# A change to a kernel

A Trainium2 kernel in Tile. Each change is traced through the code before it is run; then its result is given, and at the end why.

## The inputs

From the reference program:

~~~python
D_MODEL = 2048
BATCH = 1
SEQ = 512
DEPTH = 1
DEC_BATCH = 8
DEC_SEQ = 8
PAST_LEN = 2048
PAGE_SIZE = 128
N_BRANCH = 4
BRANCH_W = D_MODEL // 2
A_HD = 64
A_HEADS = BRANCH_W // A_HD
A_DECAY_LORA = 64
A_AAA_LORA = 64
B_HD = 64
B_HEADS = BRANCH_W // B_HD
B_KV_HEADS = B_HEADS // 8
WINDOW = 128
ROPE_THETA = 10000.0
C_HEADS = 8
C_V = BRANCH_W // C_HEADS
C_QK = C_V // 2
C_CONV = 4
D_HEADS = 8
D_QK = BRANCH_W // D_HEADS
D_V = BRANCH_W // D_HEADS
CHUNK = 64
LN_EPS = 1e-5
NEG_INF = -1e30
ALPHA = (2 * DEPTH) ** 0.25
BETA = (8 * DEPTH) ** -0.25
A_COLS = 3 * BRANCH_W + A_DECAY_LORA + A_AAA_LORA
B_COLS = (B_HEADS + 2 * B_KV_HEADS) * B_HD
C_CONV_COLS = 2 * C_HEADS * C_QK
C_COLS = C_CONV_COLS + C_HEADS * C_V + 2 * C_HEADS
D_COLS = D_HEADS * (2 * D_QK + D_V)
MIX_COLS = A_COLS + B_COLS + C_COLS + D_COLS
IN_COLS = MIX_COLS + N_BRANCH * BRANCH_W + N_BRANCH * D_MODEL
kernel_name = 'hybrid_rwkv7_swa_mlstm_retention_step'
_first_inputs = setup_inputs
~~~

The reference program's inputs, by name, type and shape:

~~~text
x_prompt: float32 [1, 512, 2048]
x_sample: float32 [8, 8, 2048]
state_rwkv_S: float32 [1, 8, 16, 64, 64]
state_rwkv_shift: float32 [1, 8, 3200]
cache_swa_k: float32 [1, 8, 128, 2, 64]
cache_swa_v: float32 [1, 8, 128, 2, 64]
state_mlstm_C: float32 [1, 8, 8, 64, 128]
state_mlstm_n: float32 [1, 8, 8, 64]
state_mlstm_m: float32 [1, 8, 8]
state_mlstm_conv: float32 [1, 8, 3, 1024]
state_ret_S: float32 [1, 8, 8, 128, 128]
w_in: float32 [1, 2048, 21904]
a_mu: float32 [1, 3200]
a_w0: float32 [1, 1024]
a_w_up: float32 [1, 64, 1024]
a_a0: float32 [1, 1024]
a_a_up: float32 [1, 64, 1024]
a_k_k: float32 [1, 1024]
a_k_a: float32 [1, 1024]
a_r_k: float32 [1, 16, 64]
a_ln_g: float32 [1, 1024]
a_ln_b: float32 [1, 1024]
b_sinks: float32 [1, 16]
c_conv_w: float32 [1, 4, 1024]
c_conv_b: float32 [1, 1024]
c_i_bias: float32 [1, 8]
c_f_bias: float32 [1, 8]
c_ln_g: float32 [1, 1024]
c_ln_b: float32 [1, 1024]
d_ln_g: float32 [1, 1024]
d_ln_b: float32 [1, 1024]
w_branch: float32 [1, 4, 1024, 2048]
w_out: float32 [1, 2048, 2048]
ln_g: float32 [1, 2048]
ln_b: float32 [1, 2048]
~~~

## The kernel

This version passes the check below. Parts that the changes do not touch are left out, as marked.

~~~python
from contextlib import ExitStack
from types import SimpleNamespace
import numpy as np
import concourse.bass as bass
import concourse.tile as tile
from concourse import mybir
from concourse._compat import with_exitstack
FP32 = mybir.dt.float32
F32R = mybir.dt.float32r
ACTF = mybir.ActivationFunctionType
ALU = mybir.AluOpType
AX = mybir.AxisListType
PSUM = bass.MemoryType.PSUM
NOSYNC = mybir.DependencyInfo(mybir.DependencyClass.NoSync, mybir.DependencyReason.DATA)
DRAM = bass.MemoryType.DRAM
P = 128
D = 2048
SEQ = 512
NB = 8
DS = 8
PAST = 2048
T = SEQ + NB * DS
SPL = 288
EPS = 1e-5
NEG = -1e30
# ... lines 26 to 31 stand in the diff
FIRST = {0: ("a_lo", 0), 1: ("a_k0", 0), 4: ("a_lo", 8)}
BEFORE_SEVEN = 4
AFTER_SEVEN = 2
DECAY_C = 0.5 * float(np.exp(-0.5))
OFF_A, OFF_B, OFF_C, OFF_D, OFF_Z, OFF_G = 0, 3200, 4480, 6544, 9616, 13712
def _tile_columns():
    cols, at = [], {}
    def add(name, idx):
        at[name] = len(cols)
        cols.append(np.asarray(idx))
    r = np.arange
    perm_b = np.concatenate([np.concatenate([64 * j + r(64), 512 + 64 * j + r(64)]) for j in range(8)])
    add("a_lo", OFF_A + 3072 + r(128))
    for j in range(8):
        for n, s in enumerate("rkv"):
            add(f"a_{s}{j}", OFF_A + 1024 * n + 128 * j + r(128))
    add("b_k", OFF_B + 1024 + r(128))
    add("b_v", OFF_B + 1152 + r(128))
    for j in range(8):
        add(f"b_q{j}", OFF_B + perm_b[128 * j:128 * j + 128])
    for j in range(4):
        add(f"c_q{j}", OFF_C + 128 * j + r(128))
        add(f"c_k{j}", OFF_C + 512 + 128 * j + r(128))
    for h in range(8):
        add(f"c_v{h}", OFF_C + 1024 + 128 * h + r(128))
        for n, s in enumerate("qkv"):
            add(f"d_{s}{h}", OFF_D + 1024 * n + 128 * h + r(128))
    for i in range(4):
        for j in range(8):
            blk = perm_b[128 * j:128 * j + 128] if i == 1 else 128 * j + r(128)
            add(f"z{i}_{j}", OFF_Z + 1024 * i + blk)
        for c in range(16):
            add(f"g{i}_{c}", OFF_G + 2048 * i + 128 * c + r(128))
    return cols, at, perm_b
SLOT = {n: i for i, n in enumerate([f"c_v{h}" for h in range(8)] + [f"d_{s}{h}" for h in range(8) for s in "vqk"])}
COLS, AT, PERM_B = _tile_columns()
NTILE = len(COLS)
PP, _n = {}, 0
for _name, _k in (("mu", 25), ("w0", 8), ("a0", 8), ("k_k", 8), ("k_a", 8), ("r_k", 8), ("a_g", 8), ("a_b", 8),
                  ("conv_w", 32), ("conv_b", 8), ("c_g", 8), ("c_b", 8), ("d_g", 8), ("d_b", 8),
                  ("sink", 16), ("sink_s", 1), ("gbias", 2)):
# ... lines 73 to 75 left out
def _constants():
# ... lines 77 to 98 left out
    rm[:, SEQ::8] = 0
    c["rm128"] = rm[:8]
    c["cmask"] = np.where(i[:, None] <= i[None], 0, NEG).astype(f)
    c["cmask_s"] = np.where((iu * blk) > 0, 0, NEG).astype(f)
    def rope(d):
        inv = (10000.0 ** (-np.arange(0, d, 2) / d)).astype(f)
        ang = (pos.astype(f)[:, None] * inv[None]).astype(f).astype(np.float64)
        co, si = np.cos(ang).astype(f).T, np.sin(ang).astype(f).T
        n = P // d
        return (np.tile(np.concatenate([co, co]), (n, 1)), np.tile(np.concatenate([-si, si]), (n, 1)))
    c["cos64"], c["sin64"] = rope(64)
    c["cos128"], c["sin128"] = rope(128)
    lg = np.log1p(-np.exp2(-5.0 - np.arange(8.0)))
    rel = (i[None] - i[:, None])[:, None, :]
    sc = 128.0 ** -0.5
    dec = np.where(rel >= 0, np.exp(np.maximum(rel, 0) * lg[None, :, None]), 0) * sc
    c["ddec"] = dec.astype(f).reshape(P, 1024)
    dec64 = dec[:64, :, :64] * blk[:64, None, :]
    c["ddec_s"] = np.concatenate([dec64, dec64]).astype(f).reshape(P, 512)
    c["dq"] = np.tile(np.exp((np.arange(128) + 1.0)[None] * lg[:, None]).astype(f).reshape(1, 1024), (P, 1))
    c["dk"] = (np.exp((127.0 - i)[:, None] * lg[None]) * sc).astype(f)
    c["dk_s"] = (np.exp((7.0 - i % 8)[:, None] * lg[None]) * sc).astype(f)
    cc = np.arange(256)[None]
    c["bmask"] = np.where((cc >= i[:, None]) & (cc <= 128 + i[:, None]), 0, NEG).astype(f)
    tq = (i % 8)[:, None]
    old = np.where(i[None] >= tq, 0, NEG)
    col = np.arange(64)[None, None]
    new = np.where((col // 8 == np.arange(8)[None, :, None]) & (col % 8 <= tq[:, :, None]), 0, NEG)
    c["bmask_s"] = np.concatenate([np.repeat(old[:, None], 8, 1), new], 2).astype(f).reshape(P, 8 * 192)
    c["gam128"] = np.exp(128 * lg)
    c["gam8"] = np.exp(8 * lg)
    return c
HB = 32
NG = 3
NJ = 11
CONST = _constants()
GAM128 = [float(v) for v in CONST.pop("gam128")]
GAM8 = [float(v) for v in CONST.pop("gam8")]
FILL_FIRST = 24
FILL_NORM = 4
FILL_SQUARES = 1
# ... lines 140 to 146 stand in the diff
FILL_VALUES = 3
FILL_OUT = 9
ROWS_BEFORE = 18
ROWS_STORE = 2
ROWS_LOAD = 8
ROWS_AFTER = 12
ROWS_JOIN = 2
def shift_mix(S, pool, ps, col, out, result):
    V, act, tt, stt = S.V, S.act, S.tt, S.stt
    pa = pool.tile([P, 1 + SEQ + 72], FP32, tag="pa", name="pa", bufs=2)
    sv = pa[:, 1 + SEQ:].rearrange("p (b t) -> p b t", b=8)
    V.memset(pa[:, 0:1], 0.0)
    V.tensor_copy(out=sv[:, :, 0], in_=S.shift[:, col])
    act(pa[:, 1:1 + SEQ].rearrange("p (a b) -> p a b", a=2), ps[:, :, 0:256])
    act(sv[:, :, 1:9], ps[:, 1, 256:320].rearrange("p (b t) -> p b t", b=8))
    V.tensor_copy(out=S.oshift[:, col, 0:1], in_=pa[:, SEQ:SEQ + 1])
    V.tensor_copy(out=S.oshift[:, col, 1:9], in_=sv[:, :, 8])
    os = out[:, SEQ:].rearrange("p (b t) -> p b t", b=8)
    yield
    tt(out[:, 0:SEQ], pa[:, 0:SEQ], pa[:, 1:1 + SEQ], ALU.subtract)
    tt(os, sv[:, :, 0:8], sv[:, :, 1:9], ALU.subtract)
    yield
    mu = S.par("mu", col)
    stt(out[:, 0:SEQ], out[:, 0:SEQ], mu, pa[:, 1:1 + SEQ], ALU.mult, ALU.add)
    stt(os, os, mu, sv[:, :, 1:9], ALU.mult, ALU.add)
    return result
def branch_a(S):
    with S.tc.tile_pool(name="bra", bufs=1) as pool:
        a = RwkvBranch(S, pool)
        a.prepare(0)
        a.triangle(0)
        a.ask(1, "kr")
        S.pump(FILL_FIRST)
        a.grams(0)
        for j in range(8):
            if j < 7:
                a.prepare(j + 1)
                a.triangle(j + 1)
            if j < 6:
                a.ask(j + 2, "kr")
# ... lines 187 to 189 left out
        S.nc.sync.dma_start(out=S.O["o_shift"], in_=S.oshift)
class RwkvBranch:
# ... lines 192 to 195 left out
    def __init__(self, S, pool):
        self.S, self.pool = S, pool
# ... lines 198 to 200 left out
        S.shift = pool.tile([P, 25, 8], FP32, name="shift")
        nc.sync.dma_start(out=S.shift, in_=S.I["s_shift"])
        S.oshift = pool.tile([P, 25, 9], FP32, name="oshift")
# ... lines 204 to 215 left out
        for h in range(2):
            r = self.HALF[h]
            S.G.tensor_copy(out=self.Z[r, :, h, self.SLOT_I[h]],
                            in_=S.ident[r, r].unsqueeze(1).to_broadcast([64, 9, 64]))
# ... lines 220 to 230 left out
        S = self.S
# ... lines 232 to 243 left out
    def prepare(self, j):
        S, pool, nc = self.S, self.pool, self.S.nc
        V, G, act, tt, stt, mm, tr, pm = S.V, S.G, S.act, S.tt, S.stt, S.mm, S.tr, S.pm
# ... lines 247 to 250 left out
        V.tensor_scalar(out=kk, in0=k, scalar1=S.par("k_k", j), scalar2=None, op0=ALU.mult)
        act(sq, kk, ACTF.Square)
        S.pump(FILL_SQUARES)
        ps = pm()
# ... lines 255 to 274 left out
        V.tensor_tensor_scan(out=cum, data0=self.rm, data1=s1, initial=0.0, op0=ALU.mult, op1=ALU.add)
# ... lines 276 to 284 left out
        for dst, n, c0, c1 in ((nb, P, 0, 4), (nb4, 64, 4, 5)):
            m = 2 * (c1 - c0)
            V.tensor_copy(out=dst[0:n].rearrange("p (h d) -> p h d", h=m),
                          in_=nr[0:n, 2 * c0:2 * c1].unsqueeze(2).to_broadcast([n, m, 64]))
        S.pump(FILL_NORM)
        for c0, c1 in ((0, 4), (4, 5)):
            ps = pm()
            for c in range(c0, c1):
                src, n = (nb[:, c * P:c * P + P], P) if c < 4 else (nb4[0:64], 64)
                tr(ps[:, (c - c0) * P:(c - c0) * P + n], src, S.ident[0:n, 0:n])
# ... lines 295 to 298 left out
        stt(t2, ta, 1.0, kk, ALU.add, ALU.mult)
        tt(kk, kk, s1)
        V.tensor_scalar(out=ta, in0=ta, scalar1=-1.0, scalar2=S.pph[:, 16 + j:17 + j], op0=ALU.add, op1=ALU.mult)
        stt(k, ta, 1.0, k, ALU.add, ALU.mult)
# ... lines 303 to 324 left out
    def invert(self, TT, mu, tu, tmp, m12):
        S, n = self.S, 36 * NG
        act, mm, tr, pm, V = S.act, S.mm, S.tr, S.pm, S.V
        for _ in range(ROWS_BEFORE):
            yield 1
        for i in range(HB - 1):
            a = min(i // NG + 1, NJ)
            w = HB - 1 - i
            S.tt(tmp[0:n, 0:a, 0:w], tu[0:n, 0:a, i:i + 1].to_broadcast([n, a, w]),
                 mu[0:n, i, i + 1:HB].unsqueeze(1).to_broadcast([n, a, w]), eng=S.G)
            S.tt(tu[0:n, 0:a, i + 1:HB], tu[0:n, 0:a, i + 1:HB], tmp[0:n, 0:a, 0:w], ALU.subtract, eng=S.G)
            yield 1
        for _ in range(ROWS_STORE):
            yield 1
        td = S.dpool.tile([36, NJ, NG, HB], FP32, tag="td", name="td", bufs=2)
        S.paced(S.nc.sync.dma_start(out=td.rearrange("c a g t -> g c a t"), in_=tu[0:n]))
        for _ in range(ROWS_LOAD):
# ... lines 342 to 347 left out
        for _ in range(ROWS_AFTER):
# ... lines 349 to 360 left out
        for _ in range(ROWS_JOIN):
            yield 1
        ps = [pm() for _ in range(2)]
# ... lines 364 to 366 left out
        two = lambda x: x.rearrange("p c t -> p (c t)")
        act(two(g[down[0]]), ps[0][down[0], 0:9 * HB], scale=-1.0)
        V.tensor_scalar(out=two(g[down[1]]), in0=ps[1][down[1], 0:9 * HB], scalar1=-1.0, scalar2=None, op0=ALU.mult)
        for _ in range(ROWS_JOIN):
            yield 1
        ps = [pm() for _ in range(2)]
# ... lines 373 to 381 left out
        for _ in range(ROWS_JOIN):
            yield 1
    def triangle(self, j):
        S, nc, st = self.S, self.S.nc, self.st[j]
        V, act, tt, mm, pm = S.V, S.act, S.tt, S.mm, S.pm
# ... lines 387 to 389 left out
        for c0, n in ((0, 8), (8, 1)):
            S.pump(FILL_PRODUCTS if c0 == 0 else 1)
            ps = [pm() for _ in range(2)]
# ... lines 393 to 398 left out
            for h in range(2):
                rs = self.HALF[h]
                tt(m1[rs, c0:c0 + n], ps[h][rs, 0:64 * n].rearrange("p (c t) -> p c t", c=n),
                   mk[rs].unsqueeze(1).to_broadcast([64, n, 64]))
# ... lines 403 to 415 left out
        nc.sync.dma_start(out=mu[0:36 * NG].rearrange("p a b -> p (a b)"),
                          in_=m1d.unsqueeze(0).broadcast_to([NG, 36, HB * HB]))
        S.side.append(self.invert(self.TT[j % 2], mu, tu, tmp, m12))
    def grams(self, j):
        S, nc, st = self.S, self.S.nc, self.st[j]
        V, G, act, tt, stt, mm, tr, pm = S.V, S.G, S.act, S.tt, S.stt, S.mm, S.tr, S.pm
# ... lines 422 to 432 left out
        for c0, n in ((0, 4), (4, 4), (8, 1)):
            S.pump(2)
            grams = [pm() for _ in range(2)]
            for c in range(n):
                for h in range(2):
                    rs = self.HALF[h]
                    kr = Z[rs, c0 + c, h, 0::2] if h == 0 else Z[rs, c0 + c, h, 0:2]
                    mm(grams[h][:, c * P:c * P + P], bk[rs, c0 + c].rearrange("p a b -> p (a b)"), kr)
            for h in range(2):
# ... lines 442 to 445 left out
                b1 = lambda x: x.unsqueeze(1).to_broadcast([64, n, 64])
                if n > 1:
                    tt(BN[rs, c0:c0 + n, 1 - self.SLOT_B[h]], pv[rs, :, 1], b1(mk[rs, 2]))
                    dst = Z[ri, c0:c0 + n, h, 0::2] if h == 0 else Z[ri, c0:c0 + n, h, 0:2]
                    tt(dst, pv[ri], mk[ri, 1:3].unsqueeze(1).to_broadcast([64, n, 2, 64]))
# ... lines 451 to 491 left out
    def recur(self, j):
        S, nc, st = self.S, self.S.nc, self.st.pop(j)
        V, G, act, tt, stt, mm, tr, pm = S.V, S.G, S.act, S.tt, S.stt, S.mm, S.tr, S.pm
# ... lines 495 to 498 left out
        e8 = S.eye8.rearrange("p (a b) -> p a b", a=8).unsqueeze(3).to_broadcast([P, 8, 8, 8])
        for s in range(2):
            G.tensor_tensor(out=krm[:, :, s].rearrange("p b (a t) -> p b a t", a=8),
                            in0=st["krs"][:, s].rearrange("p (a t) -> p a t", a=8).unsqueeze(1).to_broadcast([P, 8, 8, 8]),
                            in1=e8, op=ALU.mult)
        yt = self.tile("e0", (9, 64))
        two = lambda x: x.rearrange("p a b -> p (a b)")
# ... lines 506 to 511 left out
        for c in range(8):
# ... lines 513 to 525 left out
            for h in range(2):
                rs, ri = self.HALF[h], self.HALF[1 - h]
                cs = slice(64 * h, 64 * h + 64)
                V.tensor_scalar(out=SV[rs, c + 1, h], in0=py[rs, cs], scalar1=dl[rs, c:c + 1], scalar2=None, op0=ALU.mult)
# ... lines 530 to 544 left out
        mr = S.mrow.unsqueeze(2)
        tt(exp[:, 0], pu[:, 0:64].unsqueeze(1).to_broadcast([P, 8, 64]), mr.to_broadcast([P, 8, 64]))
        for h in range(2):
            ri = self.HALF[1 - h]
            G.tensor_tensor(out=exp[ri, 1], in0=self.Vb[ri, h].unsqueeze(1).to_broadcast([64, 8, 64]),
                            in1=mr[ri].to_broadcast([64, 8, 64]), op=ALU.mult)
# ... lines 551 to 555 left out
        ps = pm()
# ... lines 557 to 562 left out
        tt(so, so, dl[:, 8:16].unsqueeze(2).to_broadcast([P, 8, 64]))
# ... lines 564 to 570 left out
        tt(yt, yt, mv[:, :, 0:1].to_broadcast([P, 9, 64]), ALU.subtract)
        y = self.tile("e2")
        g, b = S.par("a_g", j), S.par("a_b", j)
        for c0, n in ((0, 4), (4, 4), (8, 1)):
            for h in range(2):
                ri = self.HALF[1 - h]
                tt(self.Yn[ri, 0:n, 64 * h:64 * h + 64], yt[ri, c0:c0 + n],
                   rs_[ri, c0:c0 + n].unsqueeze(2).to_broadcast([64, n, 64]))
# ... lines 579 to 589 left out
def branch_b(S):
    nc, V, mm, tr, act, tt, stt, pm = S.nc, S.V, S.mm, S.tr, S.act, S.tt, S.stt, S.pm
    with S.tc.tile_pool(name="brb", bufs=1) as pool:
        cos, sin = S.const(pool, "cos64"), S.const(pool, "sin64")
        mask = S.const(pool, "bmask")
# ... lines 595 to 598 left out
        nc.sync.dma_start(out=cv, in_=S.I["s_cv"])
        nc.sync.dma_start(out=S.O["o_ck"], in_=S.I["s_ck2"][:, DS:P])
        nc.sync.dma_start(out=S.O["o_cv"], in_=S.I["s_cv2"][:, DS:P])
        def values(ps):
            vc = pool.tile([P, T], FP32, name="bvc")
            act(S.two(vc), S.flat(ps))
            return vc
        def ask(j):
            if j < 8:
                S.ask(f"b_q{j}", lambda ps: rope(S, pool, ps, cos, sin, 32, "bqr", 3))
        S.ask("b_k", lambda ps: rope(S, pool, ps, cos, sin, 32, "bkr"))
        S.ask("b_v", values)
        ask(0)
        ask(1)
        kr = S.need("b_k")
        nc.sync.dma_start(out=S.O["o_kn"], in_=kr)
        vc = S.need("b_v")
        nc.sync.dma_start(out=S.O["o_vn"], in_=vc)
        vt = pool.tile([P, 4, P], FP32, name="bvt")
        vts = pool.tile([64, P], FP32, name="bvts")
        S.pump(2)
        p1, p2 = pm(), pm()
        for c in range(4):
            tr(p1[:, c * P:c * P + P], vc[:, c * P:c * P + P], S.ident)
        tr(p2[0:64, 0:P], vc[:, SEQ:], S.ident)
        act(vt, p1.rearrange("p (c d) -> p c d", c=4))
        act(vts, p2[0:64, 0:P])
        qs = pool.tile([P, 8, 64], FP32, name="bqs")
        kh, kl = pool.tile([P, SEQ], F32R, name="bkh"), pool.tile([P, SEQ], F32R, name="bkl")
        S.split(kh, kl, kr[:, 0:SEQ])
        def scores(j):
            qr = S.need(f"b_q{j}")
            if j == 0:
                S.pump(12)
            ask(j + 2)
            V.tensor_copy(out=qs[:, j], in_=qr[:, SEQ:])
            qh = pool.tile([P, SEQ], F32R, tag="bqh", name="bqh", bufs=2)
            ql = pool.tile([P, SEQ], F32R, tag="bql", name="bql", bufs=2)
            S.split(qh, ql, qr[:, 0:SEQ])
            sink = S.pp[:, PP["sink"]:PP["sink"] + 16].rearrange("p (e j) -> p e j", e=2)[:, :, j]
            s = pool.tile([P, 4, 2, 256], FP32, tag="bs", name="bs", bufs=2)
# ... lines 640 to 657 stand in the diff
            tt(nm, nm, sk, ALU.max)
            V.tensor_scalar(out=nm, in0=nm, scalar1=-1.0, scalar2=None, op0=ALU.mult)
            den = pool.tile([P, 4, 2], FP32, tag="bden", name="bden", bufs=2)
            sm = pool.tile([P, 4, 2], FP32, tag="bsm", name="bsm", bufs=2)
            for n in range(4):
                for e in range(2):
                    act(s[:, n, e], s[:, n, e], ACTF.Exp, bias=nm[:, n, e:e + 1], accum_out=sm[:, n, e:e + 1])
            tt(den, sk, nm, ALU.add)
            act(den, den, ACTF.Exp)
            tt(den, den, sm, ALU.add)
            V.reciprocal(out=den, in_=den)
            for e in range(2):
                tt(s[:, :, e], s[:, :, e], den[:, :, e:e + 1].to_broadcast([P, 4, 256]), eng=S.G)
            return s
# ... lines 672 to 680 stand in the diff
                    act(pt[:, e, half, n0:4], ps[:, n0 * P:512].rearrange("p (n q) -> p n q", q=P))
            S.pump(4)
            ps = pm()
            for n in range(4):
                for e in range(2):
                    rs = slice(64 * e, 64 * e + 64)
                    cs = slice(n * P, n * P + P)
                    if n:
                        mm(ps[rs, cs], vt[:, n - 1, rs], pt[:, e, 0, n], stop=False)
                    mm(ps[rs, cs], vt[:, n, rs], pt[:, e, 1, n], start=(n == 0))
            y = pool.tile([P, SEQ], FP32, tag="by", name="by", bufs=2)
            act(y, ps)
            nc.sync.dma_start(out=S.yd[1, :, j, 0:SEQ], in_=y)
        before = scores(0)
        S.pump(13)
        for j in range(8):
            after = scores(j + 1) if j < 7 else None
            S.pump(8 if j < 7 else 13)
            outputs(j, before)
            before = after
        s = pool.tile([P, 4, 2, 256], FP32, tag="bs", name="bss", bufs=2).rearrange("p a b c -> p (a b c)")
        s = s[:, 0:8 * 192].rearrange("p (b k) -> p b k", b=8)
        for b in range(8):
            S.pump(1)
            for e in range(2):
                rs = slice(64 * e, 64 * e + 64)
                ps = pm()
                q = pool.tile([P, 8, 8], FP32, tag="bqb", name="bqb", bufs=4)
                V.tensor_copy(out=q[rs], in_=qs[rs, :, b * 8:b * 8 + 8])
                q = q[rs].rearrange("p j t -> p (j t)")
                mm(ps[rs, 0:P], q, ck[rs, b])
                mm(ps[rs, P:192], q, kr[rs, SEQ:])
                stt(s[rs, b], ps[rs, 0:192], 0.125, mask_s[rs, b], ALU.mult, ALU.add)
        nm = pool.tile([P, 8], FP32, name="bnms")
        V.tensor_reduce(out=nm, in_=s, op=ALU.max, axis=AX.X)
        sink = S.par("sink_s")
        V.tensor_scalar(out=nm, in0=nm, scalar1=sink, scalar2=-1.0, op0=ALU.max, op1=ALU.mult)
        den = pool.tile([P, 8], FP32, name="bdens")
        sm = pool.tile([P, 8], FP32, name="bsms")
        for b in range(8):
# ... lines 721 to 724 left out
        tt(s, s, den.unsqueeze(2).to_broadcast([P, 8, 192]))
# ... lines 726 to 736 left out
        ps = pm()
# ... lines 738 to 745 left out
def gate_rows(S, pool, dpool):
    nc, V, A, act, tt, stt, mm, pm = S.nc, S.V, S.A, S.act, S.tt, S.stt, S.mm, S.pm
# ... lines 748 to 771 left out
    V.tensor_tensor_scan(out=F, data0=rm, data1=lf, initial=0.0, op0=ALU.mult, op1=ALU.add)
# ... lines 773 to 790 left out
    tt(samp(sc), samp(fm), m0.unsqueeze(2).to_broadcast([n, 8, 8]), ALU.add)
    tt(samp(wj), samp(lm), samp(fm)[:, :, 7:8].to_broadcast([n, 8, 8]), ALU.add)
# ... lines 793 to 815 left out
    with S.tc.tile_pool(name="brc0", bufs=1) as pool0:
        with S.tc.tile_pool(name="gates", bufs=1) as gp:
# ... lines 818 to 820 left out
def branch_c_heads(S, fmd, scd, cols):
    nc, V, mm, act, tt, stt, pm = S.nc, S.V, S.mm, S.act, S.tt, S.stt, S.pm
    with S.tc.tile_pool(name="brc", bufs=1, reuse_waits="tile") as pool:
# ... lines 824 to 826 left out
        def conv(j, ps):
# ... lines 828 to 838 left out
            for n in range(4):
                yield
                wn = w[:, n * 8 + j:n * 8 + j + 1]
                if n == 0:
                    V.tensor_scalar(out=c[:, 0:SEQ], in0=e[:, 0:SEQ], scalar1=wn, scalar2=b, op0=ALU.mult, op1=ALU.add)
                    V.tensor_scalar(out=cs, in0=es[:, :, 0:8], scalar1=wn, scalar2=b, op0=ALU.mult, op1=ALU.add)
                else:
                    stt(c[:, 0:SEQ], e[:, n:n + SEQ], wn, c[:, 0:SEQ], ALU.mult, ALU.add)
                    stt(cs, es[:, :, n:n + 8], wn, cs, ALU.mult, ALU.add)
# ... lines 848 to 850 left out
            stt(c, th, 1.0, c, ALU.add, ALU.mult)
            return c
        values = {}
        def ask(j):
            S.ask(f"c_q{j}", lambda ps: conv(j, ps), 256)
            S.ask(f"c_k{j}", lambda ps: conv(4 + j, ps), 256)
            values[j] = [pool.tile([P, T], FP32, tag="vc", name="vc", bufs=4) for _ in range(2)]
            for e in range(2):
                nc.sync.dma_start(out=values[j][e], in_=S.vd[SLOT[f"c_v{2 * j + e}"]])
        ask(0)
        for j in range(4):
# ... lines 862 to 874 left out
            vt = pool.tile([P, 5, 2, 129], FP32, tag="vt", name="vt", bufs=2)
            V.memset(vt[:, :, :, P:P + 1], 1.0)
            V.memset(vt[64:P, 4], 0.0)
            for e in range(2):
# ... lines 879 to 883 left out
                act(vt[:, 0:4, e, 0:P], p1.rearrange("p (c d) -> p c d", c=4))
                act(vt[0:64, 4, e, 0:P], p2[0:64, 0:P])
            kt = pool.tile([P, 5, P], FP32, tag="kt", name="kt", bufs=2)
            p1, p2 = pm(), pm()
            for c in range(4):
                S.tr(p1[:, c * P:c * P + P], k2[:, c * P:c * P + P], S.ident)
            S.tr(p2[0:64, 0:P], k2[:, SEQ:], S.ident)
            wj = cols[:, :, 32 + 2 * j:34 + 2 * j]
            for c in range(5):
                n = P if c < 4 else 64
                src = p1[:, c * P:c * P + P] if c < 4 else p2[0:64, 0:P]
                stt(kt[0:n, c].rearrange("p (e d) -> p e d", e=2), src.rearrange("p (e d) -> p e d", e=2), 0.0625,
                    wj[0:n, c].unsqueeze(2).to_broadcast([n, 2, 64]))
            cn0 = pool.tile([P, 8, 129], FP32, tag="scn", name="scn", bufs=1)
            nc.sync.dma_start(out=cn0, in_=S.I["s_cn"][j])
            qm = pool.tile([P, 8, 64], FP32, tag="qm", name="qm", bufs=1)
            tt(qm.rearrange("p b (a t) -> p b a t", a=8),
               qd[:, SEQ:].rearrange("p (a t) -> p a t", a=8).unsqueeze(1).to_broadcast([P, 8, 8, 8]),
               eye8.unsqueeze(3).to_broadcast([P, 8, 8, 8]))
            km = pool.tile([64, 8, P], FP32, tag="km", name="km", bufs=1)
            tt(km, kt[0:64, 4].unsqueeze(1).to_broadcast([64, 8, P]), S.mrow[0:64].unsqueeze(2).to_broadcast([64, 8, P]))
            cn = {}
            for c in range(3):
                cn[c] = pool.tile([P, 129], FP32, tag=f"cn{c}", name="cn", bufs=1)
            cn[3] = pool.tile([P, 129], FP32, tag="cn3", name="cn", bufs=2)
            for e in range(2):
                h = 2 * j + e
                rs = slice(64 * e, 64 * e + 64)
                wt = pool.tile([P, 5, P], FP32, tag="wt", name="wt", bufs=2)
                at = pool.tile([P, 5, P], FP32, tag="at", name="at", bufs=2)
                o = pool.tile([P, 5, 129], FP32, tag="o", name="o", bufs=2)
                p1 = pm()
                for c in range(4):
                    cs = slice(c * P, c * P + P)
                    mm(p1[:, cs], k2[rs, cs], q2[rs, cs])
                    stt(wt[:, c], fmb[:, e, cs], cols[:, c, h:h + 1], cm, ALU.add, ALU.add)
                p2 = pm()
                mm(p2[0:64, 0:64], k2[rs, SEQ:], q2[rs, SEQ:])
                stt(wt[0:64, 4, 0:64], fmb[0:64, e, SEQ:], cols[0:64, 4, h:h + 1], cms[0:64], ALU.add, ALU.add)
                act(wt[:, 0:4], wt[:, 0:4], ACTF.Exp)
                act(wt[0:64, 4, 0:64], wt[0:64, 4, 0:64], ACTF.Exp)
                stt(at[:, 0:4], p1.rearrange("p (c t) -> p c t", c=4), 1.0 / 32, wt[:, 0:4])
                stt(at[0:64, 4, 0:64], p2[0:64, 0:64], 1.0 / 32, wt[0:64, 4, 0:64])
                V.memset(at[64:P, 4, 0:64], 0.0)
                S.pump(2)
                ps = [pm() for _ in range(2)]
                for c in range(4):
                    pst = ps[c // 3][rs, 129 * (c % 3):129 * (c % 3) + 129]
                    mm(pst, kt[:, c, rs], vt[:, c, e])
                    if c:
                        stt(cn[c][rs], cn[c - 1][rs], scb[rs, c * P + P - 1:c * P + P], pst, ALU.mult, ALU.add)
                    else:
                        V.tensor_copy(out=cn[c][rs], in_=pst)
                S.pump(5)
                ps = [pm() for _ in range(2)]
                for c in range(4):
                    cs = slice(c * P, c * P + P)
                    po = ps[c // 3][:, 129 * (c % 3):129 * (c % 3) + 129]
                    mm(po, at[:, c], vt[:, c, e], stop=(c == 0))
                    if c:
                        mm(po, qd[rs, cs], cn[c - 1][rs], start=False)
                act(o[:, 0:3], ps[0][:, 0:387].rearrange("p (c v) -> p c v", c=3))
                act(o[:, 3], ps[1][:, 0:129])
                S.pump(2)
                po = pm()
                mm(po[0:64, 0:129], at[:, 4, 0:64], vt[:, 4, e], stop=False)
                for b in range(8):
                    mm(po[0:64, 0:129], qm[rs, b], cn0[rs, b], start=False, stop=(b == 7))
                act(o[0:64, 4], po[0:64, 0:129])
                V.memset(o[64:P, 4, P:129], 1.0)
                den = pool.tile([P, 5], FP32, tag="den", name="den", bufs=2)
                d = o[:, :, P]
                V.tensor_scalar(out=den, in0=d, scalar1=-1.0, scalar2=None, op0=ALU.mult)
                tt(den, den, d, ALU.max)
                tt(den, den, cols[:, :, 64 + h], ALU.max)
                V.reciprocal(out=den, in_=den)
                head_out(S, pool, o, 2, h, "c", den)
            scl = scb[:, SEQ:].rearrange("p (b t) -> p b t", b=8)[:, :, 7:8]
            tt(cn0, cn0, scl.to_broadcast([P, 8, 129]))
            for b0 in range(0, 8, 2):
                pst = pm()
                for b in range(b0, b0 + 2):
                    for e in range(2):
                        rs = slice(64 * e, 64 * e + 64)
                        mm(pst[rs, (b - b0) * 129:(b - b0) * 129 + 129], km[:, b, rs], vt[0:64, 4, e])
                cv = cn0[:, b0:b0 + 2]
                tt(cv, cv, pst[:, 0:258].rearrange("p (b v) -> p b v", b=2), ALU.add)
            nc.sync.dma_start(out=S.O["o_cn"][j], in_=cn0)
            nc.sync.dma_start(out=S.O["p_cn"][j], in_=cn[3])
        nc.sync.dma_start(out=S.O["o_conv"], in_=convo)
def rope(S, pool, ps, cos, sin, half, name, bufs=2):
    nc = S.nc
    x = pool.tile([P, T], FP32, tag="rx", name="rx", bufs=2)
    S.act(S.two(x), S.flat(ps))
    sw = pool.tile([P, T], FP32, tag="rsw", name="rsw", bufs=2)
    for p0 in range(0, P, 2 * half):
        nc.sync.dma_start(out=sw[p0:p0 + half], in_=x[p0 + half:p0 + 2 * half])
        nc.sync.dma_start(out=sw[p0 + half:p0 + 2 * half], in_=x[p0:p0 + half])
    r = pool.tile([P, T], FP32, tag=name, name=name, bufs=bufs)
    yield
    S.tt(r, x, cos)
    yield
    yield
    yield
    S.tt(sw, sw, sin, eng=S.G)
# ... lines 989 to 995 stand in the diff
    sw = pool.tile([P, T], FP32, tag="rsw", name="rsw", bufs=2)
# ... lines 997 to 1003 stand in the diff
    yield
    S.tt(sw, sw, sin)
    yield
    S.tt(r, r, sw, ALU.add)
    return r
def branch_d(S):
    nc, V, mm, act, tt, stt, pm = S.nc, S.V, S.mm, S.act, S.tt, S.stt, S.pm
    with S.tc.tile_pool(name="brd", bufs=1) as pool:
        cos, sin = S.const(pool, "cos128"), S.const(pool, "sin128")
        eye8 = S.eye8.rearrange("p (a b) -> p a b", a=8)
# ... lines 1014 to 1020 stand in the diff
        ddec = S.const(pool, "ddec").rearrange("p (h t) -> p h t", h=8)
        ddec_s = S.const(pool, "ddec_s").rearrange("p (h t) -> p h t", h=8)
        dq = S.const(pool, "dq").rearrange("p (h t) -> p h t", h=8)
        dk, dk_s = S.const(pool, "dk"), S.const(pool, "dk_s")
        for h in range(8):
# ... lines 1026 to 1032 stand in the diff
            tt(qd[:, SEQ:].rearrange("p (c t) -> p c t", c=8), qr[:, SEQ:].rearrange("p (c t) -> p c t", c=8),
               dq[:, h, 0:8].unsqueeze(1).to_broadcast([P, 8, 8]))
            kt = pool.tile([P, 5, P], FP32, tag="kt", name="kt", bufs=2)
            vt = pool.tile([P, 5, P], FP32, tag="vt", name="vt", bufs=2)
            for src, dst, key in ((kr, kt, True), (vc, vt, False)):
                p1 = pm()
                for c in range(4):
                    S.tr(p1[:, c * P:c * P + P], src[:, c * P:c * P + P], S.ident)
                p2 = pm()
                S.tr(p2[0:64, 0:P], src[:, SEQ:], S.ident)
                if key:
                    act(dst[:, 0:4], p1.rearrange("p (c d) -> p c d", c=4), scale=dk[:, h:h + 1])
                    act(dst[0:64, 4], p2[0:64, 0:P], scale=dk_s[0:64, h:h + 1])
                else:
                    act(dst[:, 0:4], p1.rearrange("p (c d) -> p c d", c=4))
                    act(dst[0:64, 4], p2[0:64, 0:P])
            S.pump(1)
            at = pool.tile([P, 4, P], FP32, tag="at", name="at", bufs=2)
            p1 = pm()
            for c in range(4):
                cs = slice(c * P, c * P + P)
                mm(p1[:, cs], kr[:, cs], qr[:, cs])
            tt(at, p1.rearrange("p (c t) -> p c t", c=4), ddec[:, h].unsqueeze(1).to_broadcast([P, 4, P]))
            ats = pool.tile([64, 64], FP32, tag="ats", name="ats", bufs=2)
            p2 = pm()
            mm(p2[0:64, 0:64], kr[:, SEQ:], qr[:, SEQ:])
            tt(ats, p2[0:64, 0:64], ddec_s[0:64, h])
            S.pump(2)
            pst = pm()
            for c in range(4):
                mm(pst[:, c * P:c * P + P], kt[:, c], vt[:, c])
            st = pool.tile([P, 4, P], FP32, tag="dst", name="dst", bufs=2)
            V.tensor_copy(out=st[:, 0], in_=pst[:, 0:P])
            for c in range(1, 4):
                stt(st[:, c], st[:, c - 1], GAM128[h], pst[:, c * P:c * P + P], ALU.mult, ALU.add)
            S.pump(4)
            o = pool.tile([P, 5, P], FP32, tag="o", name="o", bufs=2)
            po = pm()
            for c in range(4):
                cs = slice(c * P, c * P + P)
                mm(po[:, cs], at[:, c], vt[:, c], stop=(c == 0))
# ... lines 1074 to 1082 left out
            tt(qm.rearrange("p b (a t) -> p b a t", a=8),
               qd[:, SEQ:].rearrange("p (a t) -> p a t", a=8).unsqueeze(1).to_broadcast([P, 8, 8, 8]),
               eye8.unsqueeze(3).to_broadcast([P, 8, 8, 8]))
            po = pm()
            mm(po[0:64, 0:P], ats, vt[0:64, 4], stop=False)
# ... lines 1088 to 1091 left out
            tt(km, kt[0:64, 4].unsqueeze(1).to_broadcast([64, 8, P]), S.mrow[0:64].unsqueeze(2).to_broadcast([64, 8, P]))
            for b4 in range(2):
                pst = pm()
                for b in range(4):
                    mm(pst[:, b * P:b * P + P], km[:, b4 * 4 + b], vt[0:64, 4])
                sv = s0[:, b4 * 4:b4 * 4 + 4]
                stt(sv, sv, GAM8[h], pst.rearrange("p (b v) -> p b v", b=4), ALU.mult, ALU.add)
            nc.sync.dma_start(out=S.O["o_ret"][h], in_=s0)
            head_out(S, pool, o, 3, h, "d")
def head_out(S, pool, o, i, h, which, den=None):
    nc, V, act, pm = S.nc, S.V, S.act, S.pm
# ... lines 1103 to 1119 left out
    for c in range(5):
        n = P if c < 4 else 64
        V.tensor_scalar(out=o[0:n, c, 0:P], in0=o[0:n, c, 0:P], scalar1=mv[0:n, c, 0:1], scalar2=r[0:n, c:c + 1],
                        op0=ALU.subtract, op1=ALU.mult)
# ... lines 1124 to 1133 left out
def input_forms(S, pool, keep, seven, t1):
    act, tt = S.act, S.tt
    for k in range(8):
        x = pool.tile([P, 2, T], FP32, tag="xs2", name="xs2")
        S.paced(S.nc.sync.dma_start(out=x, in_=S.I["xT"][:, k::8]))
        for _ in range(5):
# ... lines 1140 to 1153 left out
class Seven:
    def __init__(self, S, seven, t1, spool, evpool, jobs):
        self.S, self.seven, self.t1, self.spool, self.ev = S, seven, t1, spool, evpool
        self.units, self.before, self.after, self.ready = [], {}, {}, {}
# ... lines 1158 to 1169 left out
    def form(self, name, k):
        S, f = self.S, self.seven
# ... lines 1172 to 1174 left out
        k, half = {"B11": (k, 0), "T1": (k, 1), "B21": (8 + k, 0), "B22": (8 + k, 1)}[name]
        ts = slice(half * SPL, half * SPL + SPL)
        return S.xh[k][:, ts], S.xl[k][:, ts]
    def first_form(self, q):
        S = self.S
# ... lines 1180 to 1183 left out
    def load(self, s, key, name, half, pool, tag, bufs):
        def f():
            s[key] = pool.tile([P, 8, P], FP32, tag=tag, name=tag, bufs=bufs)
            self.S.nc.sync.dma_start(out=s[key], in_=self.S.I["wi"][AT[name]][:, 8 * half:8 * half + 8])
        return f
    def bank(self, s, which):
        S = self.S
# ... lines 1191 to 1198 left out
    def close(self, s, key, name, parts):
        def f():
            S = self.S
            out = s[key] = S.zpool.tile([P, T], FP32, tag="zs", name="zs", bufs=2)
            for t0, t1, src in parts():
                if name in SLOT:
                    S.act(out[:, t0:t1], src)
                    continue
                S.act(out[:, t0:t1], src, ACTF.Tanh, scale=0.5)
                if name[0] == "z":
                    S.stt(out[:, t0:t1], out[:, t0:t1], 1.0, src, ALU.add, ALU.mult)
        return f
    def store(self, s, key, name):
        def f():
            S = self.S
            if name in SLOT:
                out = S.vd[SLOT[name]]
            else:
                i, j = (int(v) for v in name[1:].split("_"))
# ... lines 1218 to 1220 left out
    def pair(self, na, nb):
        S, s, u = self.S, {}, len(self.units)
        at, before, after = self.at, self.before, self.after
# ... lines 1224 to 1227 left out
        def add(u0, out, a, b, op, new=False):
# ... lines 1229 to 1237 left out
        for src, b, which, first, last in (("A11", "B11", "X", 1, 0), ("A12", "B21", "Z", 1, 1),
# ... lines 1239 to 1241 left out
            for g in range(2):
                self.units.append((s, src, g, [(which, b, first and g == 0, last and g == 1)]))
# ... lines 1244 to 1246 left out
        def result(key, half, which, other):
            def f():
                if key not in s:
                    s[key] = self.ev.tile([P, 2, SPL], FP32, tag=key, name=key, bufs=1)
                S.tt(s[key][:, half], self.bank(s, which), s[other], ALU.add)
# ... lines 1252 to 1259 left out
    def single(self, name):
        S, s, u = self.S, {}, len(self.units)
        at, before, after = self.at, self.before, self.after
        at(before, u - 5, self.load(s, "A11", name, 0, S.wpool, "raw", 3))
        at(before, u - 4, self.load(s, "A12", name, 1, S.wpool, "raw", 3))
        for src, both in (("A11", (("X", "B11"), ("W", "T1"))), ("A12", (("W", "B22"), ("X", "B21")))):
            for g in range(2):
                self.units.append((s, src, g, [(w, b, src == "A11" and g == 0, src == "A12" and g == 1) for w, b in both]))
# ... lines 1268 to 1274 left out
    def split(self, u):
        if 0 <= u < len(self.units):
            s, src, g, _ = self.units[u]
            self.ready[u] = self.S.split_weights(s[src][:, 4 * g:4 * g + 4])
# ... lines 1279 to 1286 left out
    def run(self, stop):
        S = self.S
        while self.pos < stop:
# ... lines 1290 to 1292 left out
            s, src, g, outs = self.units[u]
# ... lines 1294 to 1310 left out
def hybrid_kernel(ctx: ExitStack, tc: tile.TileContext, I, O):
    nc = tc.nc
    PE = nc.tensor
# ... lines 1314 to 1339 left out
    dpool = ctx.enter_context(tc.tile_pool(name="dram", bufs=1, space=DRAM))
# ... lines 1341 to 1346 left out
    def pm(name="pm"):
        return psm.tile([P, 512], FP32, tag="pm", name=name)
    def stt(out, in0, scalar, in1, op0=ALU.mult, op1=ALU.mult):
        V.scalar_tensor_tensor(out=out, in0=in0, scalar=scalar, in1=in1, op0=op0, op1=op1)
    def tt(out, in0, in1, op=ALU.mult, eng=None):
# ... lines 1352 to 1355 left out
        PE.matmul(out=out, lhsT=lhsT, rhs=rhs, start=start, stop=stop)
    ordered = InOrder(PE)
    def mm(out, lhsT, rhs, start=True, stop=True, **k):
        ordered.matmul(out=out, lhsT=lhsT, rhs=rhs, start=start, stop=stop, **k)
# ... lines 1360 to 1363 left out
    def split(hi, lo, src, scale=None):
        if scale is None:
            act(hi, src)
            tt(lo, src, hi.bitcast(FP32), ALU.subtract)
        else:
            act(hi, src, scale=scale)
            stt(lo, src, scale, hi.bitcast(FP32), ALU.mult, ALU.subtract)
    early = {}
    def load_early(name, k0):
        raw = wpool.tile([P, 8, P], FP32, tag="raw", name="raw", bufs=3)
        nc.sync.dma_start(out=raw, in_=I["wi"][AT[name]][:, k0:k0 + 8])
        early[AT[name], k0] = raw
# ... lines 1376 to 1395 left out
    def split_weights(src):
        wh = wpool.tile([P, 4, P], F32R, tag="wh", name="wh", bufs=3)
        wl = wpool.tile([P, 4, P], F32R, tag="wl", name="wl", bufs=3)
        a = nc.scalar.activation(out=wh, in_=src, func=ACTF.Copy)
        b = nc.vector.tensor_tensor(out=wl, in0=src, in1=wh.bitcast(FP32), op=ALU.subtract)
        A.mark, V.mark = a.ins.name, b.ins.name
        return wh, wl
    def dense_steps(src, nk, hi, lo, spl=SPL, order=False, first=None):
        parts = ((0, 0, spl), (1, spl, T))
        raws, groups = {}, {}
        def prepare(g):
            if g in groups or g >= nk // 4:
                return
            if g % 2 == 0:
                raw = early.pop((first, 4 * g), None)
                if raw is None:
                    raw = wpool.tile([P, 8, P], FP32, tag="raw", name="raw", bufs=3)
                    nc.sync.dma_start(out=raw, in_=src[:, 4 * g:4 * g + 8])
# ... lines 1414 to 1417 left out
        ps = psd.tile([P, 2, 512], FP32, tag="d", name="psd")
# ... lines 1419 to 1428 left out
    def dense(src, nk, hi, lo, spl=SPL):
        for ps in dense_steps(src, nk, hi, lo, spl):
            pass
        return ps
    def gate_steps():
        yield None
        ps = psd.tile([P, 2, 512], FP32, tag="d", name="psd")
        for k0 in range(0, 16, 8):
            raw = wpool.tile([P, 8, P], FP32, tag="raw", name="raw", bufs=3)
            nc.sync.dma_start(out=raw, in_=I["wg"][:, k0:k0 + 8])
            for q in range(0, 8, 4):
# ... lines 1440 to 1444 left out
                for k in range(4):
                    kk = k0 + q + k
# ... lines 1447 to 1456 left out
    def later(name, steps):
        if step_finish(name, steps):
            finishing.append((name, steps))
    def step_finish(name, steps):
        try:
            next(steps)
# ... lines 1463 to 1472 left out
    def start():
        if asked or work:
            name, finish, spl = (asked or work).pop(0)
            if name in branch_steps:
                steps = branch_steps.pop(name)
            elif name == "c_g":
                steps = gate_steps()
            else:
                steps = dense_steps(I["wi"][AT[name]], 16, xh, xl, spl, True, AT[name])
            next(steps)
            current.append([name, finish, steps, 8 if name[0] == "w" else 16])
    def pump(n):
        for _ in range(n):
            finishing[:] = [f for f in finishing if step_finish(*f)]
            if side and next(side[0], None) is None:
                side.pop(0)
            if not current:
                start()
            if not current:
                return
            c = current[0]
            ps = next(c[2])
            c[3] -= 1
            if c[3] == AHEAD and len(current) == 1:
                start()
            if c[3] == 0:
                for _ in c[2]:
                    pass
                current.pop(0)
                end(c[0], c[1], ps)
    def duet():
        jobs = [asked.pop(0) for _ in range(2)]
        steps = [dense_steps(I["wi"][AT[j[0]]], 16, xh, xl, j[2], True, AT[j[0]]) for j in jobs]
        for q in steps:
            next(q)
        for both in zip(*steps):
            pass
        for job, ps in zip(jobs, both):
# ... lines 1511 to 1530 left out
    V.tensor_scalar(out=pph[:, 0:16], in0=pp[:, PP["w0"]:PP["w0"] + 16], scalar1=0.5, scalar2=None, op0=ALU.mult)
    V.tensor_scalar(out=pph[:, 16:24], in0=pp[:, PP["k_a"]:PP["k_a"] + 8], scalar1=0.5, scalar2=None, op0=ALU.mult)
# ... lines 1533 to 1539 left out
    def finish_z(i, j):
        def f(ps):
            zs = zpool.tile([P, T], FP32, tag="zs", name="zs", bufs=2)
            act(two(zs), flat(ps), ACTF.Tanh, scale=0.5)
            stt(two(zs), two(zs), 1.0, flat(ps), ALU.add, ALU.mult)
            for _ in range(STORE):
# ... lines 1546 to 1548 left out
    def finish_g(i, j):
        def f(ps):
            gs = zpool.tile([P, T], FP32, tag="zs", name="zs", bufs=2)
            act(two(gs), flat(ps), ACTF.Tanh, scale=0.5)
            for _ in range(STORE):
# ... lines 1554 to 1556 left out
    vd = dpool.tile([len(SLOT), P, T], FP32, name="vd")
    def finish_v(n):
        def f(ps):
            vs = zpool.tile([P, T], FP32, tag="zs", name="vs", bufs=2)
            act(two(vs), flat(ps))
            for _ in range(STORE):
                yield
            paced(nc.sync.dma_start(out=vd[n], in_=vs))
        return f
    work = [(f"{b}_v{h}", finish_v(SLOT[f"{b}_v{h}"]), SPL) for b in "cd" for h in range(8)]
    work += [(f"z{i}_{j}", finish_z(i, j), SPL) for i in range(4) for j in range(8)]
    work += [(f"g{i}_{c}", finish_g(i, c), SPL) for i in ORDER for c in range(16)]
# ... lines 1569 to 1575 left out
    S = SimpleNamespace(**{k: v for k, v in locals().items() if k != "ctx"})
# ... lines 1577 to 1584 left out
    rest = [(f"d_{name}{h}",) for h in range(8) for name in "qk"] + work[BEFORE_SEVEN:]
# ... lines 1586 to 1600 left out
    p2 = ctx.enter_context(tc.tile_pool(name="p2", bufs=1, reuse_waits="tile"))
    y0ctx = ctx.enter_context(ExitStack())
    y0 = y0ctx.enter_context(tc.tile_pool(name="y0", bufs=1, reuse_waits="tile"))
    ys = [([], []) for _ in range(4)]
# ... lines 1605 to 1618 left out
    def wb_steps(n, c):
        steps = dense_steps(I["wb"][ORDER[n], c], 8, *ys[n], SPL, True)
        next(steps)
# ... lines 1622 to 1628 left out
        yield from steps
    def finish_wb(n, c):
        def f(pb):
            th = gates.pop((n, c))
            if n == 0:
                stt(two(merged[c]), two(th), 1.0, flat(pb), ALU.add, ALU.mult)
            else:
                stt(two(th), two(th), 1.0, flat(pb), ALU.add, ALU.mult)
                tt(merged[c], merged[c], th, ALU.add)
            if n == 3:
# ... lines 1639 to 1641 left out
                for dst, t0, t1 in ((lo[:, 0:SEQ], 0, SEQ), (h[:, T:], SEQ, T)):
                    stt(dst, merged[c][:, t0:t1], 0.5, h[:, t0:t1].bitcast(FP32), ALU.mult, ALU.subtract)
# ... lines 1644 to 1661 left out
    work = [(f"w{n}_{c}", finish_wb(n, c), SPL) for n in range(4) for c in range(16)]
    branch_steps.update((f"w{n}_{c}", wb_steps(n, c)) for n in range(4) for c in range(16))
# ... lines 1664 to 1682 left out
    for c in range(4):
        cs = slice(c * 512, c * 512 + 512)
        pieces = []
        for k0 in range(0, 16, 2):
            raw = wpool.tile([P, 8, P], FP32, tag="raw", name="raw", bufs=3)
            nc.sync.dma_start(out=raw.rearrange("p (a b) c -> p a (b c)", a=2), in_=I["wo"][c, :, k0:k0 + 2])
            for q in range(2):
                if k0 + q < 12:
                    wh = w3.tile([P, 512], F32R, tag=f"w3h{k0 + q}", name="w3h")
                    wl = w3.tile([P, 512], F32R, tag=f"w3l{k0 + q}", name="w3l")
                elif k0 + q == 12:
# ... lines 1694 to 1710 left out
        for m, (t0, n) in enumerate(toks):
# ... lines 1712 to 1721 left out
            stt(r[:, cs], r[:, cs], ALPHA, ps[0:n], ALU.mult, ALU.add)
# ... lines 1723 to 1731 left out
            rs = p3.tile([P, 2], FP32, tag="rs", name="rs", bufs=2)[0:n]
# ... lines 1733 to 1738 left out
            for i in (3, 0, 1, 2):
# ... lines 1740 to 1745 left out
                else:
                    stt(r[:, hs], r[:, hs], mv[:, 0:1], g, ALU.subtract, ALU.mult)
                    stt(r[:, hs], r[:, hs], rs[:, 1:2], b, ALU.mult, ALU.add)
# ... lines 1749 to 1779 left out
    for at, c in ((0, gi), (32, gf), (64, gi), (96, gf)):
# ... lines 1781 to 1832 left out
def kernel(**inputs):
# ... lines 1834 to 1839 left out
    outs = {k: nc.dram_tensor("out_" + k, s, FP32, kind="ExternalOutput").ap() for k, s in OUTS.items()}
# ... lines 1841 to 1844 left out
~~~

## The check

Each version is built for the chip and then run in the instruction-level simulator with its race detector on. The run must end, and the outputs must be finite and agree with the reference within bounds. A version can fail by a data race, a semaphore race, a deadlock, NaN or inf, wrong values, a read of memory that it has not written, or a refusal by the build. The simulator fills memory that was never written with NaN and refuses most reads of bytes that still belong to an earlier tile. Tile gives a tile its slot at its first write; tiles of one tag take their slots in the order in which the code first writes them, while other ready work may be reordered; a deadlock over slots is found when the kernel is built.

## Change 1, to the kernel above

~~~diff
--- before.py
+++ after.py
@@ -26,6 +26,7 @@
 ALPHA = 2.0 ** 0.25
 ORDER = (0, 1, 2, 3)
 LOADED = 5
+LOADED_FIRST = 24
 BESIDE = 3
 AHEAD = 1
 STORE = 6
@@ -140,7 +141,6 @@
 FILL_SCAN = 4
 FILL_DECAY = 5
 FILL_BONUS = 10
-FILL_TABLES = 22
 FILL_HEAD = dict(c=10, d=7)
 FILL_PRODUCTS = 6
 FILL_TOKENS = 2
@@ -640,18 +640,20 @@
             V.memset(s[:, 0, :, 0:P], NEG)
             for n in range(4):
                 k0 = 0 if n else P
-                S.pump(1)
+                if n % 2 == 0:
+                    S.pump(2)
+                ps = pm().rearrange("p (e k) -> p e k", e=2)
                 for e in range(2):
                     rs = slice(64 * e, 64 * e + 64)
-                    ps = pm()
                     qc, kc = slice(n * P, n * P + P), slice(n * P - P + k0, n * P + P)
                     if n:
-                        mm(ps[:, 0:256], qh[rs, qc], kh[rs, kc], stop=False)
-                        mm(ps[:, 0:256], qh[rs, qc], kl[rs, kc], start=False, stop=False)
-                        mm(ps[:, 0:256], ql[rs, qc], kh[rs, kc], start=False)
+                        mm(ps[:, e], qh[rs, qc], kh[rs, kc], stop=False)
+                        mm(ps[:, e], qh[rs, qc], kl[rs, kc], start=False, stop=False)
+                        mm(ps[:, e], ql[rs, qc], kh[rs, kc], start=False)
                     else:
-                        mm(ps[:, k0:256], qr[rs, qc], kr[rs, kc])
-                    stt(s[:, n, e, k0:256], ps[:, k0:256], 0.125, mask[:, k0:256], ALU.mult, ALU.add)
+                        mm(ps[:, e, k0:256], qr[rs, qc], kr[rs, kc])
+                stt(s[:, n, :, k0:256], ps[:, :, k0:256], 0.125,
+                    mask[:, k0:256].unsqueeze(1).to_broadcast([P, 2, 256 - k0]), ALU.mult, ALU.add)
             nm = pool.tile([P, 4, 2], FP32, tag="bnm", name="bnm", bufs=2)
             V.tensor_reduce(out=nm, in_=s, op=ALU.max, axis=AX.X)
             sk = sink.unsqueeze(1).to_broadcast([P, 4, 2])
@@ -672,9 +674,9 @@
         def outputs(j, s):
             pt = pool.tile([P, 2, 2, 4, P], FP32, tag="bpt", name="bpt", bufs=2)
             for e in range(2):
+                S.pump(2)
                 for half in range(2):
                     n0 = 1 - half
-                    S.pump(1)
                     ps = pm()
                     for n in range(n0, 4):
                         tr(ps[:, n * P:n * P + P], s[:, n, e, half * P:half * P + P], S.ident)
@@ -989,7 +991,7 @@
     yield
     S.tt(r, r, sw, ALU.add)
     return r
-def rope_rows(S, pool, src, cos, sin, half, name):
+def rope_rows(S, pool, src, cos, sin, half, name, steps):
     nc = S.nc
     x = pool.tile([P, T], FP32, tag="rx", name="rx", bufs=2)
     nc.sync.dma_start(out=x, in_=src)
@@ -997,7 +999,7 @@
     for p0 in range(0, P, 2 * half):
         nc.sync.dma_start(out=sw[p0:p0 + half], in_=src[p0 + half:p0 + 2 * half])
         nc.sync.dma_start(out=sw[p0 + half:p0 + 2 * half], in_=src[p0:p0 + half])
-    for _ in range(LOADED):
+    for _ in range(steps):
         yield
     r = pool.tile([P, T], FP32, tag=name, name=name, bufs=2)
     S.tt(r, x, cos)
@@ -1014,7 +1016,8 @@
         vcs = {}
         def ask(h):
             for n, name in enumerate("qk"):
-                S.later(f"d_{name}{h}", rope_rows(S, pool, S.vd[SLOT[f"d_{name}{h}"]], cos, sin, 64, name + "r"))
+                S.later(f"d_{name}{h}", rope_rows(S, pool, S.vd[SLOT[f"d_{name}{h}"]], cos, sin, 64, name + "r",
+                                               LOADED if h else LOADED_FIRST))
             vcs[h] = pool.tile([P, T], FP32, tag="vc", name="vc", bufs=2)
             nc.sync.dma_start(out=vcs[h], in_=S.vd[SLOT[f"d_v{h}"]])
         ask(0)
@@ -1026,7 +1029,7 @@
             qr, kr, vc = S.need(f"d_q{h}"), S.need(f"d_k{h}"), vcs.pop(h)
             if h < 7:
                 ask(h + 1)
-            S.pump(6 if h else FILL_TABLES)
+            S.pump(6)
             qd = pool.tile([P, T], FP32, tag="qd", name="qd", bufs=2)
             tt(qd[:, 0:SEQ].rearrange("p (c t) -> p c t", c=4), qr[:, 0:SEQ].rearrange("p (c t) -> p c t", c=4),
                dq[:, h].unsqueeze(1).to_broadcast([P, 4, P]))
~~~

### Trace

1. Hunks in order.
 - H1: adds constant `LOADED_FIRST = 24`.
 - H2: deletes `FILL_TABLES`.
 - H3, `scores`: pumps twice with 2 instead of four times with 1. One `pm()` per `n`, viewed `[P, 2, 256]`, now serves both heads `e`. One `stt` of `[P, 2, 256 - k0]` replaces two. It touches PSUM tag "pm", tile "bs" and `mask`.
 - H4, `outputs`: one `S.pump(2)` per `e` replaces one `S.pump(1)` per `half`.
 - H5 and H6: `rope_rows` gains `steps`, which replaces `LOADED` in the yield loop.
 - H7: the call in `branch_d` passes `LOADED if h else LOADED_FIRST`.
 - H8: `S.pump(6 if h else FILL_TABLES)` becomes `S.pump(6)`.

2. Names. `FILL_TABLES` had one printed reader, `S.pump(6 if h else FILL_TABLES)`, and H8 removes it. `LOADED_FIRST` is defined at module level before use. `rope_rows` has one printed caller, and that caller now passes eight arguments to eight parameters. Lines left out may hold other readers; nothing printed shows one.

3. `rope_rows` at h = 0. `S.later` calls `step_finish`, whose `next(steps)` runs the body to the first yield: `x`, the `sw` DMAs, then yield 1. Each trip of `pump` runs `finishing[:] = [f for f in finishing if step_finish(*f)]` before any early return, so 23 further advances reach yield 24 and the next writes `r`. Could the longer wait leave a slot of "rx" or "rsw" short? For h = 0, q and k take two tiles of "rx" and of "rsw". `ask(h + 1)` comes after `need("d_q0")` and `need("d_k0")`, as before, so a third tile is still asked for only after both generators are needed. The body of `need` is left out. For h = 1 to 7 the count is 5 as before. The added yields carry no writes, and Tile orders `r` after the DMAs by dependency whatever the count. That suspicion does not hold.

4. Pump totals. In `scores` the pumps per j were 1+1+1+1 = 4 and are now 2 (n=0) + 2 (n=2) = 4. In `outputs` they were 1 four times and are now 2 twice. Is any tile half-written across a moved pump? In `scores` the `pm()` follows the pump and its `stt` precedes the next one. In `outputs` the pump precedes both halves, and each `ps` is transposed and then copied by `act`. No PSUM tile of "pm" is held open across a pump at these places, and fewer are alive per `n` than before.

5. Operands of the new `stt`. For n = 0, k0 = 128: out `s[:, 0, :, 128:256]` is [P, 2, 128], in0 `ps[:, :, 128:256]` is [P, 2, 128], and in1 is `mask[:, 128:256]` broadcast to [P, 2, 128]. For n = 1 to 3, k0 = 0 and all three are [P, 2, 256]. There is one PSUM input and one SBUF tensor input, both fp32, starting at partition 0, so the VectorE limit of one PSUM tensor input is kept. Are all bytes read written? For n = 0, columns 128..255 of each `e` are written by `mm(ps[:, e, k0:256], ...)`; columns 0..127 of `s` come from `V.memset(s[:, 0, :, 0:P], NEG)` and the `stt` skips them. For n > 0 each `ps[:, e]` is written whole. Sizes: 2 × 256 × 4 = 2048 bytes, exactly one bank.

6. Accumulate bits inside the shared bank, n = 1. e = 0 issues start, middle, last onto columns 0..255. Then e = 1 issues a matmul with the default `start=True` onto columns 256..511, which clears the bits of the whole bank. Does it destroy group e = 0? That group's last matmul, `ql[rs, qc], kh[rs, kc], start=False`, is issued earlier, and the clear drops bits, not data. With completed writes in issue order the sums of e = 0 survive, so as sequential accumulation this is sound.

7. Row tiles. `rs = slice(64 * e, 64 * e + 64)`, so e = 0 contracts over partitions 0..63 and e = 1 over 64..127. With `qh[rs, qc]` as stationary and `kh[rs, kc]` as moving operand, the e = 0 matmuls sit on row tile 0 of the array and the e = 1 matmuls on row tile 64. Both output all 128 partitions. Before the change each `e` had its own `ps = pm()`, hence its own bank. Now:
 - n = 0: `qr[0:64, 0:128]` to bank b, columns 128..255; then `qr[64:128, 0:128]` to bank b, columns 384..511.
 - n = 1: three F32R matmuls of row tile 0 to columns 0..255 of bank b', then three of row tile 64 to columns 256..511 of b'.
 - n = 3: the same in another bank.
 The columns are disjoint, but the bank and all four quadrants are the same.

8. Does something separate the third matmul of e = 0 from the first of e = 1? The Trainium skill, page "PSUM — Partial Sum Buffer", says that different row tiles may not access one PSUM bank at once, that software must synchronise them, and that writes from different row tiles of one tiling mode into one bank and quadrant raise a collision. Page "TensorE: Matmul & The Clock Gate" says that matmuls on distinct row groups run concurrently, starting about 4 ns apart. Queue order therefore does not stop the 256-column streams of the two from overlapping. Between two TensorE instructions Tile gives queue order only, which does not suffice across row tiles. No VectorE reader stands between them any more, because the `stt` moved after the `e` loop.

9. Could `mm` itself order them? It calls `ordered.matmul` of `InOrder(PE)`, whose class is left out. The name and the `NOSYNC` dependency constant suggest issue order, which is not completion order. No printed line waits on a semaphore there. Other printed places with two 64-row contractions allot a bank each, such as `grams = [pm() for _ in range(2)]` with `grams[h]`, and in the sample loop of `branch_b` a `ps = pm()` inside `for e`. In `branch_c_heads`, `mm(pst[rs, ...], km[:, b, rs], ...)` shares a bank, but `km` always contracts over partitions 0..63, so it uses one row tile. In `outputs`, `vt[:, n, rs]` contracts over all 128 rows and splits only columns. Nothing printed closes the clash of step 7.

10. Weighing. Names, slots, shapes, initialised bytes and pump counts hold. The fault that remains is two TensorE writes from row tiles 0 and 64 into one bank with nothing between them, met first at `scores(0)`, n = 0, and again at each n for all eight j. If the collision were not flagged, the values would be the next thing at risk. The forecast is a PSUM bank conflict reported as a race; what tempers it is the unseen `InOrder` class.

Verdict before the run: it fails with a data race (chance of passing: 27 in 100).

### Result

The version failed with a data race.

~~~text
PsumBankConflict: PSUM bank conflict (core 0): PE WRITE(pm_12504) and the earlier PE WRITE(pm_12504) both use PSUM bank 4, partitions 0-31, and nothing orders them: the earlier instruction is PE instruction #7456 and engine PE is only synchronized with PE instructions through #7389. PSUM collision: two Tensor Engine matmuls from different row tiles (stationary operands at SBUF partitions 0 and 64, tiling mode 64x128) write the same PSUM bank quadrant (partitions 0-127 and 0-127) without ordering. The PE array runs different row tiles of one tiling mode concurrently; on trn2 this is NRT error 1004 (PSUM_COLLISION) at 4 or more fp32 columns per matmul and silently wrong sums at 1-2 columns.
Prior Instruction I-12505 :  PE Matmult wait:S[DVE_49]>=1472 out=[dt.float32@pm_12504_set+128:[[512, 128], [1, 128]]] in=[dt.float32@bkr_12079_set:[[576, 64], [1, 128]], dt.float32@bqr_12344_set:[[576, 64], [1, 128]]] start_tensor_calc=True stop_tensor_calc=True tile_size=(64, 128) tile_position=(0, 0) 
Current Instruction I-12506 :  PE Matmult out=[dt.float32@pm_12504_set+384:[[512, 128], [1, 128]]] in=[dt.float32@bkr_12079_set+36864:[[576, 64], [1, 128]], dt.float32@bqr_12344_set+36864:[[576, 64], [1, 128]]] start_tensor_calc=True stop_tensor_calc=True tile_size=(64, 128) tile_position=(64, 0)  update:S[PE_49]+=20
~~~

## Trying a fix

Steps 7 and 8 found it. Matmuls I-12505 and I-12506 write `pm_12504` in bank 4 at offsets 128 and 384, from tile positions (0, 0) and (64, 0), unordered. Each head needs its own bank; two `n` of one head can share it.

~~~diff
--- before.py
+++ after.py
@@ -643,16 +643,21 @@
                 if n % 2 == 0:
                     S.pump(2)
-                ps = pm().rearrange("p (e k) -> p e k", e=2)
+                    ps = [pm().rearrange("p (m k) -> p m k", m=2) for _ in range(2)]
                 for e in range(2):
                     rs = slice(64 * e, 64 * e + 64)
                     qc, kc = slice(n * P, n * P + P), slice(n * P - P + k0, n * P + P)
                     if n:
-                        mm(ps[:, e], qh[rs, qc], kh[rs, kc], stop=False)
-                        mm(ps[:, e], qh[rs, qc], kl[rs, kc], start=False, stop=False)
-                        mm(ps[:, e], ql[rs, qc], kh[rs, kc], start=False)
+                        mm(ps[e][:, n % 2], qh[rs, qc], kh[rs, kc], stop=False)
+                        mm(ps[e][:, n % 2], qh[rs, qc], kl[rs, kc], start=False, stop=False)
+                        mm(ps[e][:, n % 2], ql[rs, qc], kh[rs, kc], start=False)
                     else:
-                        mm(ps[:, e, k0:256], qr[rs, qc], kr[rs, kc])
-                stt(s[:, n, :, k0:256], ps[:, :, k0:256], 0.125,
-                    mask[:, k0:256].unsqueeze(1).to_broadcast([P, 2, 256 - k0]), ALU.mult, ALU.add)
+                        mm(ps[e][:, 0, k0:256], qr[rs, qc], kr[rs, kc])
+                for e in range(2):
+                    if n == 1:
+                        stt(s[:, 0, e, P:256], ps[e][:, 0, P:256], 0.125, mask[:, P:256], ALU.mult, ALU.add)
+                        stt(s[:, 1, e], ps[e][:, 1], 0.125, mask[:, 0:256], ALU.mult, ALU.add)
+                    elif n == 3:
+                        stt(s[:, 2:4, e], ps[e], 0.125,
+                            mask[:, 0:256].unsqueeze(1).to_broadcast([P, 2, 256]), ALU.mult, ALU.add)
             nm = pool.tile([P, 4, 2], FP32, tag="bnm", name="bnm", bufs=2)
             V.tensor_reduce(out=nm, in_=s, op=ALU.max, axis=AX.X)
~~~

Each "pm" tile now takes matmuls from one row tile only, and the pair of heads takes two tiles, as `grams` does. Four tiles per `scores` call and the merged pumps remain, with six `stt` calls. Every group closes before the next start in its bank, and the unwritten 128 columns at `n` = 0 are not read. The remaining risk is slot timing or a fault elsewhere that the conflict hid, such as the longer `rope_rows` wait; both seem small. Chance of passing: 88 in 100.

The patched version passed the check.

The passing run confirms that one bank per head removes the conflict; the patched version was not run on a chip. The patch cures the fault. It keeps four tiles per `scores` call and the merged pumps, but gives up the single `stt` for both heads: six stand where the change had four. The scores of an even `n` are now read only after the matmuls of the next `n` are issued. The hunks on `outputs` and `rope_rows` passed with the rest.

## Why change 1 failed

The rule comes from the message and, in agreement, the Trainium skill's pages on PSUM and TensorE: different row tiles of one tiling mode run concurrently and must not write one PSUM bank quadrant without synchronisation. Disjoint columns do not help.

In the kernel before the change the `pm()` inside the `e` loop protected these matmuls.

A chip would be harmed too: the PSUM page measured error 1004 for such pairs at 4 or more fp32 columns. Clashes at n = 1 to 3 were not run.

The trace in hindsight. Step 7 decided it, and step 8 supplied the rule that queue order is not enough. Step 10 placed the first clash at n = 0, which the offsets in the message confirm; its `scores(0)` fits, but the message does not name j.

Step 9 left open whether the unprinted `InOrder` class orders matmuls. The message settles that: nothing ordered these two. Step 3 rested partly on the unprinted body of `need`; the patched version keeps `LOADED_FIRST` and `steps` and passes, so the longer wait did no harm in that run. Step 2 could not see unprinted readers of `FILL_TABLES`; the patched version, without that constant, was built and ran to the end. The trace named no second fault, and the patched run showed none.

To carry over. When a change packs the outputs of several matmuls into one PSUM bank, compare the start partitions of their operands in SBUF and their tiling modes: different row tiles of one tiling mode, such as 0 and 64 here, whose outputs share a quadrant need separate banks, a real wait or an explicit drain, even with disjoint columns.
